# A change to a kernel

A Trainium2 kernel in raw Bass. Each change is traced through the code before it is run; then its result is given, and at the end why.

## The inputs

From the reference program:

~~~python
D_MODEL = 1024
BATCH = 1
SEQ = 512
DEPTH = 2
N_MIXERS = 2
N_RWKV = (DEPTH + N_MIXERS - 1) // N_MIXERS
N_MLA = DEPTH // N_MIXERS
NORM_EPS = 1e-6
RWKV_HEAD = 64
RWKV_HEADS = D_MODEL // RWKV_HEAD
DECAY_LORA = 64
ICLR_LORA = 64
VRES_LORA = 32
GATE_LORA = 160
GN_EPS = 64e-5
MLA_HEADS = 16
QK_NOPE = 64
QK_ROPE = 32
V_HEAD = 64
Q_LORA = 384
KV_LORA = 256
ROPE_THETA = 10000.0
Q_BLOCK = 128
N_EXPERTS = 16
EXPERT_FF = 1024
EC_CAPACITY = 2
kernel_name = 'hybrid_rwkv7_mla_ecmoe_encoder'
~~~

The reference program's inputs, by name, type and shape:

~~~text
x: float32 [1, 512, 1024]
positions: int32 [1, 512]
norm_mix_g: float32 [2, 1024]
norm_ffn_g: float32 [2, 1024]
rw_mu: float32 [1, 6, 1024]
rw_wr: float32 [1, 1024, 1024]
rw_wk: float32 [1, 1024, 1024]
rw_wv: float32 [1, 1024, 1024]
rw_wo: float32 [1, 1024, 1024]
rw_w0: float32 [1, 2, 1024]
rw_w1: float32 [1, 2, 1024, 64]
rw_w2: float32 [1, 2, 64, 1024]
rw_a0: float32 [1, 2, 1024]
rw_a1: float32 [1, 2, 1024, 64]
rw_a2: float32 [1, 2, 64, 1024]
rw_g1: float32 [1, 1024, 160]
rw_g2: float32 [1, 160, 1024]
rw_kk: float32 [1, 1024]
rw_ka: float32 [1, 1024]
rw_rk: float32 [1, 16, 64]
rw_gn_g: float32 [1, 1024]
rw_gn_b: float32 [1, 1024]
rw_v0: float32 [0, 1024]
rw_v1: float32 [0, 1024, 32]
rw_v2: float32 [0, 32, 1024]
mla_w_in: float32 [1, 1024, 672]
mla_q_norm_g: float32 [1, 384]
mla_kv_norm_g: float32 [1, 256]
mla_w_uq: float32 [1, 384, 1536]
mla_w_ukv: float32 [1, 256, 2048]
mla_q_head_g: float32 [1, 96]
mla_k_head_g: float32 [1, 96]
mla_w_o: float32 [1, 1024, 1024]
moe_router: float32 [2, 1024, 16]
moe_w_gate: float32 [2, 16, 1024, 1024]
moe_w_up: float32 [2, 16, 1024, 1024]
moe_w_down: float32 [2, 16, 1024, 1024]
~~~

## The kernel

This version passes the check below. Parts that the changes do not touch are left out, as marked.

~~~python
from contextlib import ExitStack
import numpy as np
import concourse.bass as bass
from concourse import mybir
F32 = mybir.dt.float32
I32 = mybir.dt.int32
ALU = mybir.AluOpType
ACT = mybir.ActivationFunctionType
AX = mybir.AxisListType.X
P = 128
D = 1024
S = 512
NT = S // P
ND = D // P
# ... lines 15 to 33 left out
NE = 16
FF = 1024
CAP = 2 * S // NE
NB = 8
# ... lines 38 to 42 left out
    def __init__(self, order, count=(0,) * NB):
        self.at, self.count = {}, list(count)
# ... lines 45 to 49 left out
def trunk(nc, a):
    with ExitStack() as ctx:
        sem = lambda name: ctx.enter_context(nc.semaphore(name))
        sb = lambda name, shape, dt=F32: ctx.enter_context(nc.sbuf_tensor(name, shape, dt))
        ARENA = 54 * 1024
        arena = sb("arena", [P, ARENA])
        ident = sb("ident", [P, P])
# ... lines 57 to 77 left out
        all_banks = ctx.enter_context(nc.psum_tensor("banks", [P, NB * 512], F32))
        ps = [all_banks[:, b * 512:(b + 1) * 512] for b in range(NB)]
# ... lines 80 to 84 left out
        x_sb = common(NT, D)
# ... lines 86 to 158 left out
        ssum = tiny(4)
# ... lines 160 to 165 left out
        h_tok = moe(NT, D)
        xeT = moe(ND, 2 * CAP)
# ... lines 168 to 176 left out
        aff = tiny(NT * (NE + 2)).rearrange("p (t e) -> p t e", t=NT)
        slot = tiny(NT * (NE + 2)).rearrange("p (t e) -> p t e", t=NT)
# ... lines 179 to 182 left out
        gain_ffn = fin(D)
        early_work, late_work = fin((NT - 1) * P), fin(P)
        early_top, late_top = fin(CAP), fin(CAP)
        limit, wide_limit = fin(2), fin(2, P)
        upto, every = fin(P), fin(P)
        above = fin(2, NT, NE)
        lgT, router_pad, sel, gcol = fin(S), fin(ND, 32), fin(NE), fin(ND)
        logit = fin(NT, NE)
        iota_i = fin(CAP).bitcast(I32)
        token_i = fin(NT).bitcast(I32)
# ... lines 193 to 233 left out
        full = [sem(f"bank_full{b}") for b in range(NB)]
        free = [sem(f"bank_free{b}") for b in range(NB)]
        sq_ready = sem("squares_summed")
        rstd_ready = sem("rstd_ready")
        h_ready = sem("h_ready")
# ... lines 239 to 260 left out
        x_ready = sem("x_ready")
        router_ready = sem("router_ready")
        logit_ready = sem("logit_ready")
        limit_ready = sem("limit_ready")
        aff_ready = sem("aff_ready")
        above_ready = sem("above_ready")
        iota_ready = sem("iota_ready")
# ... lines 268 to 289 left out
        norm_sems = banks + [sq_ready, rstd_ready, h_ready]
# ... lines 291 to 293 left out
        route_sems = banks + [sq_ready, rstd_ready, h_ready, x_ready, router_ready, logit_ready, limit_ready, aff_ready, above_ready, iota_ready]
# ... lines 295 to 349 left out
        def open_job(pe, jobs, name):
            b, n = jobs[name]
            if n > 1:
                pe.wait_ge(free[b], n - 1)
            return ps[b]
        def job_full(eng, jobs, name):
            b, n = jobs[name]
            eng.wait_ge(full[b], n)
            return ps[b]
        def job_read(eng, jobs, name):
            b, n = jobs[name]
            eng.wait_ge(free[b], n)
        def by_row(v):
            return v.rearrange("p (q k) -> p q k", k=4)
# ... lines 364 to 485 left out
        def prep_act(act, piece, jb, u):
# ... lines 487 to 489 left out
            if piece[0] == "k":
                b = job_full(act, jb, ("k", u))
                act.wait_ge(cols_ready, nth(jb, u))
                nc.scalar.activation(kraw, b[:, :], ACT.Square, scale=pc[:, V_KK:V_KK + 1]).then_inc(ksq_ready, 1)
# ... lines 494 to 570 left out
        def start_pe(pe):
            for t in range(NT):
                if t == 2:
                    pe.wait_ge(ld_vec, 16 * 8)
                    b = open_job(pe, pj, "cols")
                    nc.tensor.transpose(b[:, 0:V_N * ND], vec_rows[0:V_N * ND, :], ident[0:V_N * ND, 0:V_N * ND]).then_inc(full[pj["cols"][0]], 1)
                pe.wait_ge(h_ready, t + 1)
                for i in range(2):
# ... lines 579 to 581 left out
                    last.then_inc(full[pj[("tr", t, i)][0]], 1)
# ... lines 583 to 619 left out
            for k in range(ND):
                last = nc.tensor.matmul(b[k % 4 * 32:k % 4 * 32 + 32, :], g1_sb[:, k, P:GATE], xmix_g[:, k, :], start=(k < 4), stop=(k >= 4),
                                        skip_group_check=True)
# ... lines 623 to 628 left out
        def start_act(act):
            for t in range(NT):
                act.wait_ge(ld_x[t], 16)
                nc.scalar.activation(early_tok[:, t, :], x_sb[:, t, :], ACT.Square, accum_out=ssum[:, t:t + 1]).then_inc(sq_ready, 1)
            act.wait_ge(sq_ready, NT)
# ... lines 634 to 653 left out
        def start_pool(pool):
            masks_pool(pool)
            for t in range(NT):
                pool.wait_ge(sq_ready, t + 1)
                nc.gpsimd.tensor_scalar(ssum[:, t:t + 1], ssum[:, t:t + 1], 1.0 / D, NORM_EPS, ALU.mult, ALU.add)
                pool.drain()
                nc.gpsimd.tensor_tensor(rstd4[:, t:t + 1], ssum[:, t:t + 1], mhalf[:, 0:1], ALU.pow).then_inc(rstd_ready, 1)
# ... lines 661 to 666 left out
        def start_dve(dve):
            def normed(t):
# ... lines 669 to 671 left out
                nc.vector.scalar_tensor_tensor(h_rows[:, t, :], x_sb[:, t, :], rstd4[:, t:t + 1], gain_row,
                                               ALU.mult, ALU.mult).then_inc(h_ready, 1)
            def turned(t):
                b = job_full(dve, pj, ("tr", t, 1))
                nc.vector.tensor_copy(hT[:, 4:8, t * P:(t + 1) * P], b[:, :].rearrange("p (k s) -> p k s", k=4)).then_inc(free[pj[("tr", t, 1)][0]], 1)
# ... lines 677 to 796 left out
        def pairs_pe(pe):
            for u in range(NPAIR):
# ... lines 799 to 905 left out
                for m in range(NT):
                    for d in range(2):
                        for h in range(2):
                            last = nc.tensor.matmul(ps[4 + d][half[h], token(2 * m + d)], ktok[d][half[d], m, half[h]], vtok[half[d], m, half[h]],
                                                    start=(m == 0), stop=False, skip_group_check=True)
# ... lines 911 to 915 left out
                for m in range(NT):
                    for d in range(2):
                        for h in range(2):
                            p = 1 - d
                            nc.tensor.matmul(ps[4 + d][half[h], token(2 * m + p)], ktok[d][half[p], m, half[h]], vtok[half[p], m, half[h]],
                                             start=False, stop=False, skip_group_check=True)
# ... lines 922 to 932 left out
                for m in range(NT):
                    for d in range(2):
                        for h in range(2):
                            p = 1 - d
                            last = nc.tensor.matmul(ps[4 + d][half[h], token(2 * m + p)], LRB[d][half[p], h, m, 2, :], PQ[d][half[p], h, m, 1, :],
                                                    start=False, stop=False, skip_group_check=True)
# ... lines 939 to 943 left out
                for m in range(NT):
                    for d in range(2):
                        for h in range(2):
                            last = nc.tensor.matmul(ps[4 + d][half[h], token(2 * m + d)], LRB[d][half[d], h, m, 2, :], PQ[d][half[d], h, m, 1, :],
                                                    start=False, stop=False, skip_group_check=True)
# ... lines 949 to 959 left out
                def out_part(mv, st, first):
                    for m in range(NT):
                        for p in range(2):
                            for h in range(2):
                                last = nc.tensor.matmul(ys[h][half[p ^ h], token(m)], st(half[p], h, m), mv(half[p], h, m), start=(first and m == 0),
                                                        stop=False, skip_group_check=True)
                    return last
                def out_state(n):
                    for h in range(2):
                        for d, c in ((0, n), (1, NCH - 1 - n)):
                            last = nc.tensor.matmul(ys[h][half[c % 2 ^ h], token(c // 2)], ZM[d][half[h], c % 2, c // 2, 0, :],
                                                    states[half[h], d, n, :], start=False, stop=(n == NCH - 1), skip_group_check=True)
                        if n == NCH - 1:
                            last.then_inc(full[rj[("y", h, u)][0]], 1)
                for n in range(1, NCH):
                    for d in range(2):
                        pe.wait_ge(state_ready[d], (NCH - 1) * u + n)
                        c = (n, NCH - 1 - n)[d]
                        if n < NCH - 1:
                            for h in range(2):
                                last = nc.tensor.matmul(ps[4 + d][half[h], token(c)], ZM[d][half[h], c % 2, c // 2, 1, :], states[half[h], d, n, :],
                                                        start=False, stop=(n == NCH - 2), skip_group_check=True)
                            last.then_inc(chain_ready[d] if n < NCH - 2 else full[rj[("N", d, u)][0]], 1)
                    if n == 1:
                        nc.tensor.matmul(ps[rj[("g", u)][0]][:, :], g2b_sl[0:GATE - P, :], gate_b[0:GATE - P, :], start=False,
# ... lines 985 to 1005 left out
        def y_square(act, n):
            act.wait_ge(ycen_ready, n)
            nc.scalar.activation(ysq, ytok_flat, ACT.Square).then_inc(ysq_ready, 1)
        def y_feature(act, bank, n, pair):
            act.wait_ge(full[bank], n)
            nc.scalar.activation(ytok_flat, ps[bank][:, :], ACT.Identity, bias=cols[:, bass.ds(pair + V_GNB * ND, 1)],
# ... lines 1012 to 1015 left out
        def pairs_act(act):
            act.wait_ge(mix_ready, 6 * ND)
            for u in range(NPAIR):
                more = u < NPAIR - 1
                def turned(name, dst):
                    b = job_full(act, rj, (name, u))
                    nc.scalar.copy(dst, b[:, :] if len(dst.shape) == 2 else by_head(b[:, :])).then_inc(free[rj[(name, u)][0]], 1)
# ... lines 1023 to 1026 left out
                turned("vt", flat(vtok))
                turned_heads(0)
                turned("bt0", feature_major(LRB[0], 2))
                turned("kt0", flat(ktok[0]))
# ... lines 1031 to 1036 left out
                def keys_values():
                    b = rj[("x0", u)][0]
                    job_full(act, rj, ("x0", u))
                    for d in range(2):
                        for h in range(2):
                            last = nc.scalar.copy(AQ[d][:, h, :, 1, :], ps[b + h][:, d * NT * CH:(d + 1) * NT * CH].rearrange("p (m j) -> p m j", j=CH))
                    last.then_inc(free[b], 1)
                move_first(0)
                turned("bt1", feature_major(LRB[1], 2))
                turned("kt1", flat(ktok[1]))
# ... lines 1047 to 1083 left out
                for n in range(NCH - 1):
# ... lines 1085 to 1089 left out
                    last = nc.scalar.activation(states[:, 1, n + 1, :], ps[rj[("N", 1, u)][0]][:, token(c)], ACT.Identity,
# ... lines 1091 to 1116 left out
        def pairs_pool(pool):
            for u in range(NPAIR):
                for d in range(2):
# ... lines 1120 to 1122 left out
                    nc.gpsimd.tensor_tensor(unit, unit, bc(eye.unsqueeze(1), P, 2 * NT, CH), ALU.add)
                    pool.drain()
                    nc.gpsimd.tensor_tensor(first[d].rearrange("p h m j -> p (h m) j"), unit,
                                            bc(level_mask[:, LEVELS, :].unsqueeze(1), P, 2 * NT, CH), ALU.mult).then_inc(blocks_ready, 1)
# ... lines 1127 to 1129 left out
        def y_centre(dve):
            nc.vector.tensor_reduce(stat, y3, AX, ALU.add)
# ... lines 1132 to 1134 left out
            nc.vector.tensor_tensor(y3, y3, bc(stat.unsqueeze(2), P, 8, HEAD), ALU.subtract).then_inc(ycen_ready, 1)
        def y_variance(dve, n):
            dve.wait_ge(ysq_ready, n)
            nc.vector.tensor_reduce(stat2, ysq.rearrange("p (g v) -> p g v", v=HEAD), AX, ALU.add).then_inc(yvar_ready, 1)
        def y_scale(dve, n):
            dve.wait_ge(yrstd_ready, n)
            nc.vector.tensor_tensor(ysq.rearrange("p (g v) -> p g v", v=HEAD), y3, bc(rstd8.unsqueeze(2), P, 8, HEAD), ALU.mult).then_inc(ynorm_ready, 1)
# ... lines 1142 to 1153 left out
        def pairs_dve(dve):
            for u in range(NPAIR):
                more = u < NPAIR - 1
                def masked(kind, d, dst):
                    for h in range(2):
                        name = (kind, d, h, u)
                        b = job_full(dve, rj, name)
                        nc.vector.tensor_tensor(dst[:, h, :, 0:2, :].rearrange("p m a j -> p m (a j)"), b[:, :].rearrange("p (m x) -> p m x", m=NT),
                                                bc(strict_incl[d].rearrange("p a j -> p (a j)").unsqueeze(1), P, NT, P), ALU.mult).then_inc(free[rj[name][0]], 1)
# ... lines 1163 to 1186 left out
                def part_added(t, z):
                    b = job_full(dve, rj, ("part", t, z))
                    xs = x_sb[:, t, z * 512:(z + 1) * 512]
                    nc.vector.tensor_tensor(xs, xs, b[:, :], ALU.add).then_inc(free[rj[("part", t, z)][0]], 1)
                for lv in range(LEVELS):
# ... lines 1192 to 1196 left out
                    for d in range(2):
                        name = ("X", lv, d, u)
                        job_full(dve, rj, name)
                        nc.vector.tensor_tensor(Xm[d].rearrange("p (h m) j -> p h m j", h=2), two_banks(name).rearrange("p h (m j) -> p h m j", j=CH),
                                                bc(level_mask[:, lv, :].unsqueeze(1).unsqueeze(1), P, 2, NT, CH), ALU.mult).then_inc(free[rj[name][0]], 1)
# ... lines 1202 to 1231 left out
                for d in range(2):
                    for p in range(2):
                        name = ("ZM", d, p, u)
                        b = job_full(dve, rj, name)[:, :].rearrange("p (m a j) -> p m a j", m=NT, a=2)
                        nc.vector.tensor_tensor(ZM[d][:, p, :, 1, :], b[:, :, 1, :], bc(eye.unsqueeze(1), P, NT, CH), ALU.add)
                        nc.vector.tensor_tensor(ZM[d][:, p, :, 0, :], b[:, :, 0, :],
                                                AR[u % 2][d][:, 1, :, :].rearrange("p (m z) j -> p m z j", z=2)[:, :, p, :], ALU.add).then_inc(free[rj[name][0]], 1)
                for n in range(NCH - 1):
# ... lines 1240 to 1243 left out
                    nc.vector.tensor_scalar(states[:, 0, n + 1, :], ps[rj[("N", 0, u)][0]][:, token(n)], end_dec[u % 2][:, 0, n:n + 1], None,
# ... lines 1245 to 1251 left out
        def low_rank_loads(sp, pair):
            c = bass.ds(pair * P, P)
            sp.dma_start(w2_sl, a["rw_w2"][0].rearrange("e k n -> (e k) n")[:, c]).then_inc(ld_low, 16)
            for e in range(2):
                sp.dma_start(a2_sl[half[1 - e], :], a["rw_a2"][0, e][:, c]).then_inc(ld_low, 16)
        def pair_loads(sp, pair):
            for name in "rkv":
                projection_load(sp, name, pair)
            low_rank_loads(sp, pair)
        def gate_loads(sp, pair):
            c = bass.ds(pair * P, P)
            sp.dma_start(g2a_sl, a["rw_g2"][0][0:P, c]).then_inc(ld_gate, 16)
# ... lines 1264 to 1270 stand in the diff
            order += turns(t)
        ojs = [Jobs(order + routing(2, 3), rj.count)]
        order = []
        for t in range(NT):
            order += [(("out", t, z), (2 * t + z) % 4) for z in range(2)] + turns(t)
        FIRST_OUT_BANK = 7
        NORMED = (NT, 0)
        ojs += [Jobs([(name, FIRST_OUT_BANK if name == ("out", 0, 0) else bank) for name, bank in order + routing(0, 1)])]
        ojs[0].at[("out", *HELD)] = rj[("part", *HELD)]
        tile = lambda t: slice(t * P, (t + 1) * P)
        def out_pe(pe, n):
            oj = ojs[n]
            pe.wait_ge(ld_wo[n], 16)
            def out(t, z, ks=range(ND)):
                first = (EARLY if t < 2 else 0) if n == 0 else (ND - 1 if (t, z) == (0, 0) else 0)
                b = open_job(pe, oj, ("out", t, z)) if first in ks else ps[oj[("out", t, z)][0]]
                for k in ks:
                    last = nc.tensor.matmul(b[:, :], yT[n][:, k, tile(t)], wo_at[n][:, k, z * 512:(z + 1) * 512],
                                            start=(k == first and (n, t, z) != (1, 0, 0)), stop=(k == ND - 1),
# ... lines 1290 to 1311 stand in the diff
                    job_read(pe, oj, ("lg", t))
                    last = nc.tensor.matmul(b[:, t * NE:(t + 1) * NE], lgT[:, tile(t)], sel, start=True, stop=True)
                last.then_inc(full[oj[name][0]], 1)
            def by_expert(name, ts):
                b = open_job(pe, oj, name)
                for t in ts:
                    last = nc.tensor.transpose(b[0:NE, tile(t - ts[0])], aff[:, t, 0:NE], ident[:, :])
                last.then_inc(full[oj[name][0]], 1)
            if n == 0:
                out(2, 0, range(ND - 1))
                last_y_pe(pe)
                part_pe(pe, *HELD, EARLY)
# ... lines 1324 to 1330 left out
                turn_x(0)
                for z in range(2):
                    out(2, z, range(ND - 1, ND))
                logits(0)
                turn_x(1)
                out(3, 0, range(3))
                logits(1)
                turn_x(2)
            else:
                out(0, 0, range(NPAIR - 1, ND))
                out(0, 1)
                pe.wait_ge(router_ready, 1)
                for t in range(1, NT - 1):
                    out(t, 0)
                    turn_x(t - 1)
                    out(t, 1)
                    logits(t - 1)
                out(3, 0, range(3))
                turn_x(2)
            out(3, 0, range(3, 5))
            logits(2)
# ... lines 1352 to 1386 stand in the diff
            def scaled(t):
                act.wait_ge(h_ready, NORMED[n] + t + 1)
                nc.scalar.activation(h_tok[:, t, :], h_tok[:, t, :], ACT.Copy, scale=rstd4[:, t:t + 1]).then_inc(h_done[n], 1)
            def logits(t):
                b = job_full(act, oj, ("lg", t))
                nc.scalar.copy(lgT[:, tile(t)], b[:, 0:P]).then_inc(free[6 + t % 2], 1)
            def exponentials(name, ts, count):
                b = job_full(act, oj, name)
                act.wait_ge(logit_ready, count)
                for t in ts:
                    last = nc.scalar.activation(logit[:, t, :], b[:, t * NE:(t + 1) * NE], ACT.Exp, bias=rmax[:, t:t + 1], scale=rstd4[:, t:t + 1],
                                                accum_out=rsum_t[:, t:t + 1])
                last.then_inc(free[oj[name][0]], 1)
            if n == 0:
                square(0)
                square(1)
                turned(0)
                square(2)
                logits(0)
                scaled(0)
                turned(1)
                logits(1)
                scaled(1)
            else:
                square(0)
                for t in range(1, NT - 1):
                    turned(t - 1)
                    scaled(t - 1)
                    logits(t - 1)
# ... lines 1416 to 1430 stand in the diff
            pool.wait_ge(ld_gcol[layer], 16)
            nc.gpsimd.memset(router_pad[:, :, NE:32], 0.0)
            nc.gpsimd.tensor_tensor(router_pad[:, :, 0:NE], router_sb, gcol.unsqueeze(2).to_broadcast([P, ND, NE]), ALU.mult)
            nc.gpsimd.tensor_tensor(sel, ident[:, 0:NE], ident[:, 32:32 + NE], ALU.add)
            for g in (2, 3):
                pool.drain()
                nc.gpsimd.tensor_tensor(sel, sel, ident[:, 32 * g:32 * g + NE], ALU.add)
            nc.gpsimd.memset(every, 1.0)
            nc.gpsimd.memset(upto, 1.0)
            pool.drain().then_inc(router_ready, 1)
            nc.gpsimd.affine_select(out=upto, in_=upto, compare_op=ALU.is_ge, fill=0.0, base=0, pattern=[[1, P]], channel_multiplier=-1)
            pool.wait_ge(ld_gain[2 * layer + 1], 16)
            def inverse_root(t):
                pool.wait_ge(sq_ready, NORMED[layer] + t + 1)
# ... lines 1445 to 1466 stand in the diff
                dve.wait_ge(ld_x2, 16 * NT)
            def added(t, z):
                b = job_full(dve, oj, ("out", t, z))
                xs = x_sb[:, t, z * 512:(z + 1) * 512]
                nc.vector.tensor_tensor(xs, xs, b[:, :], ALU.add).then_inc(free[oj[("out", t, z)][0]], 1)
                if z:
                    dve.drain().then_inc(x_ready, 1)
            def turned(t):
                b = job_full(dve, oj, ("tr", t, 1))
                nc.vector.tensor_copy(hT[:, 4:8, tile(t)], b[:, :].rearrange("p (k s) -> p k s", k=4)).then_inc(free[5], 1)
            added(0, 0)
            added(0, 1)
            if n == 0:
                added(1, 0)
                added(1, 1)
                turned(0)
                added(2, 0)
                added(2, 1)
                turned(1)
            else:
                for t in range(1, NT - 1):
                    added(t, 0)
                    turned(t - 1)
                    added(t, 1)
            turned(2)
            def largest(t0, t1, name):
                b = job_full(dve, oj, name)
                span = slice(t0, t1)
                nc.vector.tensor_reduce(rmax[:, span], b[:, t0 * NE:t1 * NE].rearrange("p (t e) -> p t e", e=NE), AX, ALU.max)
# ... lines 1496 to 1498 left out
            def shares(t0, t1, name):
                job_read(dve, oj, name)
                span = slice(t0, t1)
                nc.vector.reciprocal(rsum_t[:, span], rsum_t[:, span])
                dve.drain()
                nc.vector.tensor_tensor(aff[:, span, 0:NE], logit[:, span, :], rsum_t[:, span].unsqueeze(2).to_broadcast([P, t1 - t0, NE]),
                                        ALU.mult).then_inc(aff_ready, 1)
            def listed(name, work):
                b = job_full(dve, oj, name)
                nc.vector.tensor_copy(work[0:NE, :], b[0:NE, 0:work.shape[-1]]).then_inc(free[oj[name][0]], 1)
                dve.drain()
            def early_round(r):
                top = early_top[0:NE, 8 * r:8 * r + 8]
                nc.vector.max(top, early_work[0:NE, :])
                dve.drain()
                nc.vector.match_replace(early_work[0:NE, :], top, early_work[0:NE, :], -1.0)
                dve.drain()
            largest(0, NT - 1, "sel_early")
# ... lines 1517 to 1542 stand in the diff
            v = a["x"][0].rearrange("(t p) d -> p t d", p=P)
            for t in ts:
                sp.dma_start(x_sb[:, t, :], v[:, t, :]).then_inc(s[t], 16)
        def load_gain(sp, n):
            layer, which = divmod(n, 2)
            g = a[("norm_mix_g", "norm_ffn_g")[which]][layer:layer + 1, :]
            sp.dma_start(gain_ffn if which else gain_row, g.to_broadcast([P, D])).then_inc(ld_gain[n], 16)
        def load_router(sp, layer):
            sp.dma_start(router_sb, a["moe_router"][layer].rearrange("(k p) n -> p k n", p=P)).then_inc(ld_router[layer], 16)
            sp.dma_start(gcol, a["norm_ffn_g"][layer].rearrange("(k p) -> p k", p=P), allow_slow_non_contiguous=True).then_inc(ld_gcol[layer], 16)
        def route_dve(dve, layer):
            oj = ojs[layer]
            merged = late_work[0:NE, 0:CAP]
            nc.vector.tensor_tensor(merged, early_top[0:NE, :], late_top[0:NE, ::-1], ALU.max)
# ... lines 1557 to 1579 stand in the diff
            dve.drain()
            nc.vector.tensor_tensor(slot[:, :, 0:NE], slot[:, :, 0:NE], logit, ALU.add)
            dve.drain().then_inc(routed[layer], 1)
            picks(dve, 0)
        def picks(dve, first):
            ranks = iota_s.unsqueeze(1).unsqueeze(1).to_broadcast([P, NT, 2, CAP])
            of = lambda v: v[:, :, first:first + 2].unsqueeze(3).to_broadcast([P, NT, 2, CAP])
            by_expert = lambda v: v.rearrange("p t (e c) -> p t e c", e=2)
            nc.vector.tensor_tensor(by_expert(pick), ranks, of(slot), ALU.is_equal).then_inc(pick_ready, 1)
        PAIRS = NE // 2
        COMB = [7, 5, 6, 7, 5, 6, 7, 5]
        LAST_COMB = [7, 2, 3, 4, 6, 5, 7, 2]
        add_at = lambda i, j: divmod(j, 2) if i < PAIRS - 1 else (j % NT, j // NT)
# ... lines 1593 to 1601 left out
        xjs = [Jobs(order, oj.count) for oj in ojs]
        h_dram = a["out"][0]
        FIRST_REFILL, COLUMNS = RING, CPP * PAIRS - 4
        PIECES = {FIRST_REFILL: [(0, slice(0, 2)), (1, slice(2, 4))], COLUMNS: [(2 + h, slice(4 * h, 4 * h + 4)) for h in range(2)]}
        for c in range(1, 4):
            PIECES[COLUMNS + c] = [(4 * c + q, slice(2 * q, 2 * q + 2)) for q in range(4)]
# ... lines 1608 to 1630 left out
        def gather_half_pe(pe, z, xj):
            b = open_job(pe, xj, ("x", 0, z))
            for t in range(NT):
                for k in range(4):
                    last = nc.tensor.matmul(b[:, k * P:(k + 1) * P], h_tok[:, t, (4 * z + k) * P:(4 * z + k + 1) * P], pick[:, t, :],
                                            start=(t == 0 and k == 0), stop=(t == NT - 1), skip_group_check=True)
            last.then_inc(full[z], 1)
        def combination_pe(pe, i, xj):
            b = open_job(pe, xj, ("comb", i))
            for t in range(NT):
                last = nc.tensor.transpose(b[:, t * P:(t + 1) * P], pick[:, t, :], ident[:, :])
            last.then_inc(full[2], 1)
        def gather_pe(pe, i, layer):
            xj = xjs[layer]
            pe.wait_ge(ld_rows[layer], 16 * i)
            for z in range(2):
                b = open_job(pe, xj, ("x", i, z))
                for k in range(4):
                    last = nc.tensor.transpose(b[:, k * P:(k + 1) * P], xe_tok[:, (4 * z + k) * P:(4 * z + k + 1) * P], ident[:, :])
                last.then_inc(full[z], 1)
            combination_pe(pe, i, xj)
        def moe_pe(pe, layer):
            xj = xjs[layer]
            gather_first_pe(pe, layer)
            for i in range(PAIRS):
                def chunk_into(name, c, st):
                    g = i * CPP + c
                    b = open_job(pe, xj, name) if c % 2 == 0 else ps[xj[name][0]]
                    for k in range(4):
                        arrived(pe, layer, g, k)
                        for z in range(2):
                            last = nc.tensor.matmul(b[z * CAP:(z + 1) * CAP, :], st[:, k, :],
# ... lines 1663 to 1667 left out
                def columns_into(z, e, ks):
                    name, g = ("columns", z, e), COLUMNS + 2 * z + e
                    b = open_job(pe, xj, name) if 0 in ks else ps[xj[name][0]]
                    for k in ks:
                        arrived(pe, layer, g, k)
                        for q in range(2):
                            last = nc.tensor.matmul(b[q * CAP:(q + 1) * CAP, 0:256], hidT[e][:, k, :],
# ... lines 1675 to 1686 left out
                def up_to_hidden(name, e, c):
                    for h in range(2):
# ... lines 1689 to 1692 left out
                        chunk_into(name, c + h, xeT[:, 4 * h:4 * h + 4, e * CAP:(e + 1) * CAP])
                def down(e, h):
                    chunk_into(("down", i, e), 8 + 2 * e + h, hidT[e][:, 4 * h:4 * h + 4, :])
                def turn_hidden(e):
                    pe.wait_ge(hid_ready, 2 * i + e + 1)
                    b = open_job(pe, xj, ("hid", i, e))
                    for k in range(4):
                        last = nc.tensor.transpose(b[:, k * P:(k + 1) * P], hid[e][:, k * P:(k + 1) * P], ident[:, :])
# ... lines 1701 to 1746 left out
        def moe_act(act, layer):
            xj = xjs[layer]
            for i in range(PAIRS):
                for z in range(2):
                    b = job_full(act, xj, ("x", i, z))
                    nc.scalar.copy(xeT[:, 4 * z:4 * z + 4, :].rearrange("p k s -> p (k s)"), b[:, :]).then_inc(free[z], 1)
                for e in range(2):
# ... lines 1754 to 1756 left out
                    nc.scalar.activation(hid[e].rearrange("p (k q) -> p q k", k=4), by_row(b[:, :]), ACT.Tanh, scale=0.5).then_inc(tanh_ready, 1)
# ... lines 1758 to 1761 left out
                if i == PAIRS - 1:
                    for z in range(2):
                        for e in range(2):
                            name = ("columns", z, e)
                            b = job_full(act, xj, name)
                            nc.scalar.copy(ye[e * CAP:(e + 1) * CAP, z * 512:z * 512 + 256], b[0:CAP, 0:256]).then_inc(free[xj[name][0]], 1)
                    continue
                for e in range(2):
                    b = job_full(act, xj, ("down", i, e))
                    for z in range(2):
                        nc.scalar.copy(ye[e * CAP:(e + 1) * CAP, z * 512:(z + 1) * 512], b[z * CAP:(z + 1) * CAP, :])
# ... lines 1773 to 1780 left out
        def moe_dve(dve, layer):
# ... lines 1782 to 1791 left out
            for i in range(PAIRS):
                b = job_full(dve, xj, ("comb", i))
                nc.vector.tensor_copy(combT, b[:, :]).then_inc(free[2], 1)
                for e in range(2):
                    dve.wait_ge(tanh_ready, 2 * i + e + 1)
                    own = hid[e].rearrange("p (k q) -> p q k", k=4)
                    nc.vector.scalar_tensor_tensor(own, own, 1.0, by_row(ps[3][:, :]), ALU.add, ALU.mult).then_inc(free[3], 1)
                    dve.drain()
                    b = job_full(dve, xj, ("up", i, e))
                    nc.vector.scalar_tensor_tensor(own, own, half_gate[:, e:e + 1], by_row(b[:, :]), ALU.mult, ALU.mult).then_inc(free[4], 1)
# ... lines 1802 to 1806 left out
                for j in range(8):
                    t, z = add_at(i, j)
                    for e in range(2) if i == PAIRS - 1 and t == 0 else ():
                        b = job_full(dve, xj, ("columns", z, e))
                        nc.vector.tensor_copy(ye[e * CAP:(e + 1) * CAP, z * 512 + 256:(z + 1) * 512], b[CAP:P, 0:256]).then_inc(column_half[layer], 1)
                    b = job_full(dve, xj, ("add", i, j))
                    xs = x_sb[:, t, z * 512:(z + 1) * 512]
                    nc.vector.tensor_tensor(xs, xs, b[:, :], ALU.add).then_inc(free[xj[("add", i, j)][0]], 1)
# ... lines 1815 to 1844 left out
        def load_experts(sp, layer):
# ... lines 1846 to 1850 left out
            def store_tokens(t):
                sp.wait_ge(h_done[layer], t + 1)
                sp.dma_start(rows[:, t, :], h_tok[:, t, :]).then_inc(h_stored[layer], 16)
            for t in range(NT - 1):
                store_tokens(t)
            job_full(sp, ojs[layer], ("out", NT - 1, 1))
# ... lines 1857 to 1869 left out
        order = [("cols", 7)] + [(("tr", 0, i), i) for i in range(2)] + [(("tr", 1, i), 2 + i) for i in range(2)]
        order += [(("c", 0, 0), 4), (("c", 0, 1), 6), (("tr", 2, 0), 0), (("tr", 2, 1), 1), (("c", 1, 0), 5), (("c", 1, 1), 6)]
        order += [(("cT", 0, 0), 7), (("cT", 0, 1), 0), (("tr", 3, 0), 2), (("tr", 3, 1), 3), (("c", 2, 0), 4), (("c", 2, 1), 6)]
# ... lines 1873 to 1875 left out
        mj = Jobs(order, xjs[0].count)
        by_block = lambda b: b[:, :].rearrange("p (k s) -> p k s", k=4)
        def mla_in_pe(pe):
            def turn_x(t):
                job_read(pe, xjs[0], ("add", PAIRS - 1, NT + t))
                for i in range(2):
                    b = open_job(pe, mj, ("tr", t, i))
                    for k in range(4):
                        last = nc.tensor.transpose(b[:, tile(k)], x_sb[:, t, tile(4 * i + k)], ident[:, :])
                    last.then_inc(full[mj[("tr", t, i)][0]], 1)
            def down(t):
                for i in range(2):
                    job_read(pe, mj, ("tr", t, i))
# ... lines 1889 to 1893 left out
            def turn_c(t):
                pe.wait_ge(cnorm_ready, t + 1)
                for i, js in enumerate((range(4), range(4, NC))):
                    b = open_job(pe, mj, ("cT", t, i))
                    for n, j in enumerate(js):
                        last = nc.tensor.transpose(b[:, tile(n)], c_tok[:, t, tile(j)], ident[:, :])
# ... lines 1900 to 1907 left out
            nc.tensor.transpose(b[:, 0:NC + ND], norm_rows[0:NC + ND, :], ident[0:NC + ND, 0:NC + ND]).then_inc(full[mj["cols"][0]], 1)
            turn_x(0)
            turn_x(1)
            pe.wait_ge(ld_win, 16)
            down(0)
            turn_x(2)
            down(1)
            turn_c(0)
            turn_x(3)
# ... lines 1917 to 1926 left out
        def mla_in_act(act):
            for t in range(NT):
                job_read(act, xjs[0], ("add", PAIRS - 1, NT + t))
                nc.scalar.activation(early_tok[:, t, :], x_sb[:, t, :], ACT.Square, accum_out=ssum[:, t:t + 1]).then_inc(x_squared, 1)
            for t in range(NT):
# ... lines 1932 to 1936 left out
                nc.scalar.activation(prob[0][:, t, 0:QL], c_tok[:, t, 0:QL], ACT.Square, accum_out=ss_c[:, t:t + 1])
                nc.scalar.activation(prob[1][:, t, 0:KVL], c_tok[:, t, QL:QL + KVL], ACT.Square, accum_out=ss_c[:, NT + t:NT + t + 1])
# ... lines 1939 to 1948 left out
        def mla_in_pool(pool):
# ... lines 1950 to 1955 left out
            for t in range(NT):
                pool.wait_ge(x_squared, t + 1)
                nc.gpsimd.tensor_scalar(ssum[:, t:t + 1], ssum[:, t:t + 1], 1.0 / D, NORM_EPS, ALU.mult, ALU.add)
                pool.drain()
                nc.gpsimd.tensor_tensor(rstd4[:, t:t + 1], ssum[:, t:t + 1], mhalf[:, 0:1], ALU.pow).then_inc(x_rstd, 1)
# ... lines 1961 to 1968 left out
        def mla_in_dve(dve):
            def gained(name, dst, at, n):
                b = job_full(dve, mj, name)
                nc.vector.tensor_tensor(dst, b[:, 0:n * P].rearrange("p (k s) -> p k s", k=n), norm_cols[:, at:at + n].unsqueeze(2).to_broadcast([P, n, P]),
                                        ALU.mult).then_inc(free[mj[name][0]], 1)
            def turned_x(t):
                for i in range(2):
                    gained(("tr", t, i), hT[:, 4 * i:4 * i + 4, tile(t)], NC + 4 * i, 4)
# ... lines 1977 to 1981 left out
            def turned_c(t):
                gained(("cT", t, 0), cT[:, 0:4, tile(t)], 0, 4)
                gained(("cT", t, 1), cT[:, 4:NC, tile(t)], 4, NC - 4)
# ... lines 1985 to 1993 left out
            nc.vector.tensor_tensor(red, pos_f.unsqueeze(2).to_broadcast([P, NT, HALF]), freq.unsqueeze(1).to_broadcast([P, NT, HALF]), ALU.mult)
# ... lines 1995 to 2065 left out
        def keys_act(act, jobs, u, v):
            if u > 0:
                act.wait_ge(full[jobs[("Tk", u - 1, 1)][0]], jobs[("Tk", u - 1, 1)][1])
            for z in range(2):
                b = job_full(act, jobs, ("kv", u, z))
                kv = b[:, :].rearrange("p (g c) -> p g c", g=4)
                nc.scalar.activation(k_sq[:, 4 * z:4 * z + 4, :], kv[:, :, 0:NOPE], ACT.Square).then_inc(keysq_ready, 1)
                nc.scalar.copy(k_tok[:, 4 * z:4 * z + 4, 0:NOPE], kv[:, :, 0:NOPE])
                nc.scalar.copy(v[:, 2 * z:2 * z + 2, :, :].rearrange("p t h v -> p (t h) v"), kv[:, :, NOPE:]).then_inc(free[jobs[("kv", u, z)][0]], 1)
        def queries_act(act, jobs, u):
            if u > 0:
                act.wait_ge(full[jobs[("Tq", u - 1, 1)][0]], jobs[("Tq", u - 1, 1)][1])
            for z in range(2):
                b = job_full(act, jobs, ("q", u, z))
                nc.scalar.activation(q_sq[:, 4 * z:4 * z + 4, :].rearrange("p g c -> p (g c)"), b[:, 0:4 * QK], ACT.Square).then_inc(qksq_ready, 1)
# ... lines 2081 to 2087 left out
        def keys_sum_dve(dve, u):
# ... lines 2089 to 2091 left out
            nc.vector.tensor_tensor(kss.rearrange("p (t h) -> p t h", h=2), kss.rearrange("p (t h) -> p t h", h=2),
                                    krope_ss.unsqueeze(2).to_broadcast([P, NT, 2]), ALU.add).then_inc(qkss_ready, 1)
# ... lines 2094 to 2113 left out
        def queries_dve(dve, jobs, u):
            dve.wait_ge(qksq_ready, 2 * u + 2)
            nc.vector.tensor_reduce(qss, q_sq, AX, ALU.add).then_inc(qkss_ready, 1)
# ... lines 2117 to 2149 left out
        def attn_pe(pe):
            for u in range(NPAIR):
                more = u < NPAIR - 1
                def first_out(ks):
                    for k in ks if not more else ():
# ... lines 2155 to 2158 left out
                        nc.tensor.matmul(ps[aj[("part", 0, 0)][0]][:, :], yT[1][:, k, tile(0)], wo_at[1][:, k, 0:512], start=(k == 0), stop=False,
                                         skip_group_check=True)
# ... lines 2161 to 2275 left out
        def _(pool):
# ... lines 2277 to 2279 left out
            nc.gpsimd.affine_select(out=ident[:, :], in_=ident[:, :], compare_op=ALU.not_equal, fill=1.0,
                                    base=0, pattern=[[-1, P]], channel_multiplier=1)
# ... lines 2282 to 2340 left out
        def _(sp):
# ... lines 2342 to 2355 left out
            sp.wait_ge(h_ready, NT)
# ... lines 2357 to 2403 left out
            for z, g in enumerate(("mla_q_head_g", "mla_k_head_g")):
                sp.dma_start(head_gain[:, z, :], a[g][0:1, :].to_broadcast([P, QK])).then_inc(ld_mla, 16)
# ... lines 2406 to 2423 left out
            for j in range(8):
# ... lines 2425 to 2427 left out
                sp.dma_start(o[:, t, c], x_sb[:, t, c]).then_inc(stored, 16)
# ... lines 2429 to 2446 left out
~~~

## The check

Each version is built for the chip and then run in the instruction-level simulator with its race detector on. The run must end, and the outputs must be finite and agree with the reference within bounds. A version can fail by a data race, a semaphore race, a deadlock, NaN or inf, wrong values, a read of memory that it has not written, or a refusal by the build. The simulator fills memory that was never written with NaN and refuses most reads of bytes that still belong to an earlier tile.

## Change 1, to the kernel above

~~~diff
--- before.py
+++ after.py
@@ -1264,7 +1264,7 @@
             sp.dma_start(g2b_sl[0:GATE - P, :], a["rw_g2"][0][P:GATE, c]).then_inc(ld_gate, 16)
         HELD = (1, 0)
         BEHIND_PAIRS = {(2, 0): 2, (2, 1): 3, (0, 0): 0, (0, 1): 1, (1, 1): 4, (3, 0): 0, (3, 1): 1}
-        routing = lambda a, b: [("sel_early", a), ("at_early", b), ("sel_late", a), ("at_late", b), ("limit", a), ("rank", b)]
+        routing = lambda a, b: [("sel_early", a), ("at_early", b), ("sel_late", a), ("at_late", b), ("limit", a), ("rank", b), ("count", a)]
         turns = lambda t: [(("tr", t, i), 4 + i) for i in range(2)] + [(("lg", t), 6 + t % 2)]
         order = [(("out", t, z), bank) for (t, z), bank in BEHIND_PAIRS.items()]
         for t in range(NT):
@@ -1290,22 +1290,27 @@
                                             skip_group_check=((n, t, z) in ((0, *HELD), (1, 0, 0))))
                 if ND - 1 in ks:
                     last.then_inc(full[oj[("out", t, z)][0]], 1)
+            def turn_half(t, i):
+                b = open_job(pe, oj, ("tr", t, i))
+                for k in range(4):
+                    last = nc.tensor.transpose(b[:, tile(k)], x_sb[:, t, tile(4 * i + k)], ident[:, :])
+                last.then_inc(full[4 + i], 1)
             def turn_x(t):
                 pe.wait_ge(x_ready, t + 1)
                 for i in range(2):
-                    b = open_job(pe, oj, ("tr", t, i))
-                    for k in range(4):
-                        last = nc.tensor.transpose(b[:, tile(k)], x_sb[:, t, tile(4 * i + k)], ident[:, :])
-                    last.then_inc(full[4 + i], 1)
-            def logits(t):
-                for i in range(2):
-                    job_read(pe, oj, ("tr", t, i))
-                b = open_job(pe, oj, ("lg", t))
-                for k in range(ND):
+                    turn_half(t, i)
+            def logits_half(t, i):
+                job_read(pe, oj, ("tr", t, i))
+                b = ps[oj[("lg", t)][0]] if i else open_job(pe, oj, ("lg", t))
+                for k in range(4 * i, 4 * i + 4):
                     g = slice(k % 4 * 32, k % 4 * 32 + 32)
                     last = nc.tensor.matmul(b[g, 0:P], router_pad[:, k, :], hT[:, k, tile(t)], start=(k < 4), stop=(k >= 4),
                                             skip_group_check=True)
-                last.then_inc(full[6 + t % 2], 1)
+                if i:
+                    last.then_inc(full[6 + t % 2], 1)
+            def logits(t):
+                for i in range(2):
+                    logits_half(t, i)
             def select(name, ts):
                 b = open_job(pe, oj, name)
                 for t in ts:
@@ -1352,35 +1357,40 @@
             out(3, 0, range(5, 7))
             select("sel_early", range(NT - 1))
             out(3, 0, range(7, ND))
-            out(3, 1, range(5))
+            out(3, 1, range(2))
             pe.wait_ge(aff_ready, 1)
             by_expert("at_early", range(NT - 1))
-            out(3, 1, range(5, ND))
-            turn_x(3)
-            logits(3)
+            out(3, 1, range(2, 4))
+            job_read(pe, oj, ("out", 3, 0))
+            turn_half(3, 0)
+            out(3, 1, range(4, ND))
+            logits_half(3, 0)
+            pe.wait_ge(x_ready, NT)
+            turn_half(3, 1)
+            logits_half(3, 1)
             select("sel_late", (3,))
             pe.wait_ge(aff_ready, 2)
             by_expert("at_late", (3,))
-            b = open_job(pe, oj, "limit")
-            pe.wait_ge(limit_ready, 1)
-            for i in range(2):
-                last = nc.tensor.transpose(b[:, i * NE:(i + 1) * NE], wide_limit[0:NE, i, :], ident[0:NE, 0:NE])
-            last.then_inc(full[oj["limit"][0]], 1)
+            def to_rows(name, i):
+                b = open_job(pe, oj, name)
+                pe.wait_ge(limit_ready, i + 1)
+                nc.tensor.transpose(b[:, 0:NE], wide_limit[0:NE, i, :], ident[0:NE, 0:NE]).then_inc(full[oj[name][0]], 1)
+            to_rows("limit", 0)
             b = open_job(pe, oj, "rank")
             pe.wait_ge(above_ready, 1)
             rank = b[:, 0:2 * NT * NE].rearrange("p (i t e) -> p i t e", i=2, t=NT)
-            for i in range(2):
-                nc.tensor.matmul(rank[:, i, :, :], upto, above[:, i, :, :], start=(i == 0), stop=False, skip_group_check=True)
-                for t in range(NT - 1):
-                    later = NT - 1 - t
-                    last = nc.tensor.matmul(rank[:, i, t + 1:NT, :], every, above[:, i, t:t + 1, :].to_broadcast([P, later, NE]),
-                                            start=False, stop=(i == 1 and t == NT - 2), skip_group_check=True)
+            nc.tensor.matmul(b[:, 0:2 * NT * NE], upto, above.rearrange("p i t e -> p (i t e)"), start=True, stop=False, skip_group_check=True)
+            for t in range(NT - 1):
+                last = nc.tensor.matmul(rank[:, :, t + 1:NT, :], every, above[:, :, t:t + 1, :].to_broadcast([P, 2, NT - 1 - t, NE]),
+                                        start=False, stop=(t == NT - 2), skip_group_check=True)
             last.then_inc(full[oj["rank"][0]], 1)
+            to_rows("count", 1)
         def out_act(act, n):
             oj = ojs[n]
             def square(t):
                 act.wait_ge(x_ready, t + 1)
-                nc.scalar.activation(h_tok[:, t, :], x_sb[:, t, :], ACT.Square, accum_out=ssum[:, t:t + 1]).then_inc(sq_ready, 1)
+                to = h_tok[:, t, :] if t < NT - 1 else xeT.rearrange("p k s -> p (k s)")
+                nc.scalar.activation(to, x_sb[:, t, :], ACT.Square, accum_out=ssum[:, t:t + 1]).then_inc(sq_ready, 1)
             def turned(t):
                 b = job_full(act, oj, ("tr", t, 0))
                 nc.scalar.copy(hT[:, 0:4, tile(t)], b[:, :].rearrange("p (k s) -> p k s", k=4)).then_inc(free[4], 1)
@@ -1416,15 +1426,12 @@
                     square(t)
             turned(2)
             logits(2)
-            if n == 1:
-                scaled(2)
             exponentials("sel_early", range(NT - 1), 1)
+            scaled(2)
+            turned(3)
             square(3)
-            turned(3)
             logits(3)
             exponentials("sel_late", (3,), 2)
-            if n == 0:
-                scaled(2)
             scaled(3)
         def out_pool(pool, layer):
             pool.wait_ge(ld_router[layer], 16)
@@ -1445,22 +1452,26 @@
                 nc.gpsimd.tensor_scalar(ssum[:, t:t + 1], ssum[:, t:t + 1], 1.0 / D, NORM_EPS, ALU.mult, ALU.add)
                 pool.drain()
                 nc.gpsimd.tensor_tensor(rstd4[:, t:t + 1], ssum[:, t:t + 1], mhalf[:, 0:1], ALU.pow).then_inc(rstd_ready, 1)
-            for t in range(NT):
-                if layer == 1 or t < NT - 1:
-                    inverse_root(t)
-                if layer == 0 and t == NT - 2:
-                    inverse_root(NT - 1)
-                if t == NT - 1:
-                    nc.gpsimd.iota(iota_i, [[1, CAP]], base=1, channel_multiplier=0)
-                    nc.gpsimd.iota(token_i, [[P, NT]], base=0, channel_multiplier=1)
-                    nc.gpsimd.memset(slot[:, :, NE:NE + 2], -1.0)
-                    nc.gpsimd.memset(aff[:, :, NE:NE + 2], 0.0)
-                    pool.drain().then_inc(iota_ready, 1)
+            def gained(t, h):
+                o = slice(h * 512, (h + 1) * 512)
+                nc.gpsimd.tensor_tensor(h_tok[:, t, o].rearrange("p (k q) -> p q k", k=4), by_row(x_sb[:, t, o]),
+                                        by_row(gain_ffn[:, o]), ALU.mult)
+            for t in range(NT - 1):
+                inverse_root(t)
                 for h in range(2):
-                    o = slice(h * 512, (h + 1) * 512)
-                    nc.gpsimd.tensor_tensor(h_tok[:, t, o].rearrange("p (k q) -> p q k", k=4), by_row(x_sb[:, t, o]),
-                                            by_row(gain_ffn[:, o]), ALU.mult)
+                    gained(t, h)
                 pool.drain().then_inc(h_ready, 1)
+            nc.gpsimd.iota(iota_i, [[1, CAP]], base=1, channel_multiplier=0)
+            nc.gpsimd.iota(token_i, [[P, NT]], base=0, channel_multiplier=1)
+            nc.gpsimd.memset(slot[:, :, NE:NE + 2], -1.0)
+            nc.gpsimd.memset(aff[:, :, NE:NE + 2], 0.0)
+            pool.drain().then_inc(iota_ready, 1)
+            job_read(pool, ojs[layer], ("out", NT - 1, 0))
+            gained(NT - 1, 0)
+            pool.wait_ge(x_ready, NT)
+            gained(NT - 1, 1)
+            pool.drain().then_inc(h_ready, 1)
+            inverse_root(NT - 1)
         def out_dve(dve, n):
             oj = ojs[n]
             if n == 0:
@@ -1517,26 +1528,24 @@
             shares(0, NT - 1, "sel_early")
             added(3, 0)
             listed("at_early", early_work)
-            for r in range(3):
+            for r in range(4):
                 early_round(r)
             added(3, 1)
-            early_round(3)
             turned(3)
             early_round(4)
             largest(3, NT, "sel_late")
             dve.sem_inc(hT_read[n], 1)
             shares(3, NT, "sel_late")
-            early_round(5)
             listed("at_late", late_work)
             for r in range(CAP // 8):
                 nc.vector.max(late_top[0:NE, 8 * r:8 * r + 8], late_work[0:NE, :])
-                if r < 2:
-                    nc.vector.max(early_top[0:NE, 8 * r + 48:8 * r + 56], early_work[0:NE, :])
+                if r < 3:
+                    nc.vector.max(early_top[0:NE, 8 * r + 40:8 * r + 48], early_work[0:NE, :])
                 dve.drain()
                 if r < CAP // 8 - 1:
                     nc.vector.match_replace(late_work[0:NE, :], late_top[0:NE, 8 * r:8 * r + 8], late_work[0:NE, :], -1.0)
-                if r < 1:
-                    nc.vector.match_replace(early_work[0:NE, :], early_top[0:NE, 48:56], early_work[0:NE, :], -1.0)
+                if r < 2:
+                    nc.vector.match_replace(early_work[0:NE, :], early_top[0:NE, 8 * r + 40:8 * r + 48], early_work[0:NE, :], -1.0)
                 dve.drain()
             route_dve(dve, n)
         def load_x(sp, s, ts=range(NT)):
@@ -1557,23 +1566,24 @@
             dve.drain()
             nc.vector.tensor_reduce(limit[0:NE, 0:1], merged, AX, ALU.min)
             dve.drain()
+            nc.vector.tensor_copy(wide_limit[0:NE, 0, :], limit[0:NE, 0:1].to_broadcast([NE, P])).then_inc(limit_ready, 1)
             nc.vector.tensor_scalar(early_work[0:NE, 0:CAP], merged, limit[0:NE, 0:1], None, ALU.is_gt)
-            dve.drain()
-            nc.vector.tensor_reduce(limit[0:NE, 1:2], early_work[0:NE, 0:CAP], AX, ALU.add)
-            dve.drain()
-            nc.vector.tensor_copy(wide_limit[0:NE, :, :], limit[0:NE, :].unsqueeze(2).to_broadcast([NE, 2, P])).then_inc(limit_ready, 1)
             dve.wait_ge(iota_ready, 1)
             nc.vector.tensor_copy(iota_s, iota_i)
+            dve.drain()
+            b = job_full(dve, oj, "limit")
+            per_expert = lambda v: v[:, 0:NE].unsqueeze(1).to_broadcast([P, NT, NE])
+            nc.vector.tensor_tensor(above[:, 0, :, :], aff[:, :, 0:NE], per_expert(b), ALU.is_gt)
+            nc.vector.tensor_tensor(above[:, 1, :, :], aff[:, :, 0:NE], per_expert(b), ALU.is_equal).then_inc(above_ready, 1)
+            nc.vector.tensor_reduce(limit[0:NE, 1:2], early_work[0:NE, 0:CAP], AX, ALU.add)
+            dve.drain().then_inc(free[oj["limit"][0]], 1)
+            nc.vector.tensor_copy(wide_limit[0:NE, 1, :], limit[0:NE, 1:2].to_broadcast([NE, P])).then_inc(limit_ready, 1)
             nc.vector.tensor_copy(row_cols[:, :, :, 0], token_i.unsqueeze(2).to_broadcast([P, NT, NE // 2]))
-            b = job_full(dve, oj, "limit")
-            per_expert = lambda i: b[:, i * NE:(i + 1) * NE].unsqueeze(1).to_broadcast([P, NT, NE])
-            nc.vector.tensor_tensor(above[:, 0, :, :], aff[:, :, 0:NE], per_expert(0), ALU.is_gt)
-            nc.vector.tensor_tensor(above[:, 1, :, :], aff[:, :, 0:NE], per_expert(0), ALU.is_equal).then_inc(above_ready, 1)
             nc.vector.tensor_copy(row_cols[:, :, :, 1:3], aff[:, :, 0:NE].rearrange("p t (i c) -> p t i c", c=2))
-            dve.drain()
-            nc.vector.tensor_tensor(logit, above[:, 1, :, :], per_expert(1), ALU.mult).then_inc(free[oj["limit"][0]], 1)
-            dve.drain()
             ranks = job_full(dve, oj, "rank")[:, 0:2 * NT * NE].rearrange("p (i t e) -> p i t e", i=2, t=NT)
+            b = job_full(dve, oj, "count")
+            nc.vector.tensor_tensor(logit, above[:, 1, :, :], per_expert(b), ALU.mult).then_inc(free[oj["count"][0]], 1)
+            dve.drain()
             nc.vector.tensor_tensor(above, above, ranks, ALU.mult).then_inc(free[oj["rank"][0]], 1)
             dve.drain()
             nc.vector.tensor_tensor(slot[:, :, 0:NE], above[:, 0, :, :], above[:, 1, :, :], ALU.add)
~~~

### Trace

1. The hunks in order.
   - `routing` gains `("count", a)`: bank 2 in layer 0, bank 0 in layer 1.
   - PE: `turn_x` and `logits` are split into halves (banks 4, 5, 6/7, `hT`, `x_sb`).
   - PE tail: `out(3, 1)` is cut into 2+2+4, with the first half turn of token 3 before the last part and its half logits and second half turn after it. "limit" and "count" become separate transposes, and the rank product becomes one 128-column matmul plus three.
   - ACT: `square(3)` writes `xeT`; `scaled(2)`, `turned(3)` and `square(3)` are reordered.
   - Pool: iota and memsets come before token 3. Token 3's gain follows the `out` reads, and `inverse_root(3)` comes last.
   - DVE: early rounds are 4+1, then three in the late loop. `route_dve` publishes the limit first and the count second.

2. Bank counts. On bank `a` the order is sel_early, sel_late, limit, count; on `b` it is at_early, at_late, rank. "count" waits for every earlier read of bank `a`, including limit's, which `dve.drain().then_inc(free[oj["limit"][0]], 1)` gives after both `above` writes. Count's own read gives one increment. `xjs = [Jobs(order, oj.count) for oj in ojs]` takes the larger count, so later jobs shift by one with it. In layer 1 the first gather's bank 0 therefore also waits for the count read. This is consistent.

3. Does the limit/rank/count exchange deadlock?
   - DVE writes `wide_limit[.,0]` and increments `limit_ready` to 1. It then waits `iota_ready` and full "limit".
   - PE's `to_rows("limit", 0)` waits for 1 and transposes [16,128] into [128,16].
   - DVE writes `above` and raises `above_ready`, reduces, drains and frees the limit bank, then writes `wide_limit[.,1]` and raises `limit_ready` to 2.
   - PE runs rank on `above_ready`, then count on 2. DVE waits for full rank, then full count. Nothing PE waits for lies behind a later DVE wait, so no cycle exists.

4. DVE hazards in that block.
   - `early_work` from `is_gt` is read by the reduce; the drain after `iota_s` lies between.
   - `limit[.,1:2]` is drained before its copy.
   - `above[:,1]` is read for `logit` after that same drain.
   - `logit` is drained before the slot add.
   - The in-place `above * ranks` overwrites what PE reads, but only after `job_full(dve, oj, "rank")`, which PE's last rank matmul raises. The Trainium skill's TensorE page says matmuls complete in program order, so the earlier reads are over.

5. Rank arithmetic. `above` is [P,2,4,16], contiguous, so 128 columns. The first matmul has `start=True`, writes all 128 columns and sets their bits. For t=0,1,2 the outputs are `rank[:, :, t+1:NT, :]` with 2x3x16, 2x2x16 and 2x1x16 elements, and the broadcast right sides match. `stop` falls at t=2. By the PSUM page, a matmul without `first_mm` adds where the bit is set, so the sums equal the old ones. `upto` is finished before `iota_ready`, which DVE waits on before it raises `above_ready`.

6. Early top list. Rounds 0..3 fill 0:32 and round 4 fills 32:40. In the late loop r=0,1,2 fill 40:48, 48:56 and 56:64. `match_replace` after r=0 and r=1 removes the slices just found, with drains between. That makes eight groups of 8, equal to CAP=64.

7. Token 3 on PE. `job_read(pe, oj, ("out", 3, 0))` waits for the increment carried by the DVE add itself. `turn_half(3, 0)` reads columns 0:512, which that add wrote, while the z=1 add writes 512:1024. Bank 4 needs `turned(2)` on ACT. `logits_half(3, 0)` waits for ACT's `turned(3)` and opens bank 7, which needs the read of lg 1. Each k<4 starts its own quadrant. The second half adds k=4..7 and raises `full[7]` once. `out(3, 1)` opens only at `range(2)`, and its last part contains ND-1; its bank is 1 (layer 0) or 3 (layer 1), while 4, 7 and at_early's bank (3 or 1) are others. No start clears its partial sum.

8. Is there a cycle PE -> ACT -> DVE/Pool?
   - ACT before `turned(3)` needs `logit_ready` 1, from DVE after sel_early, which PE has issued.
   - It also needs `h_ready` for token 2, which needs only `square(2)`.
   - DVE's `added(3, 1)` needs all of `out(3, 1)`, issued before `logits_half(3, 0)`. PE's wait for `x_ready` 4 follows.
   - DVE's `turned(3)` needs `turn_half(3, 1)`, issued right after.
   - `largest(3, NT)` needs `logits(3)` on ACT, behind `square(3)`, which needs only `x_ready` 4. No cycle.

9. Pool token 3. Its `gained(NT - 1, 0)` reads `x_sb` columns 0:512 after the add is counted, and `gained(NT - 1, 1)` runs after `x_ready` 4. Formerly `sq_ready` ordered ACT's junk write of `h_tok[3]` before Pool's write. That write now goes to `xeT`, so the dropped order is not needed. `xeT` holds 8*128 = 1024 elements, matching `x_sb[:, 3, :]`.

10. Is `rstd4[3]` ready for ACT? `h_ready` is now raised before `inverse_root(NT - 1)`, so `scaled(3)`'s own wait does not cover it. Before it, ACT runs `exponentials("sel_late", (3,), 2)`, which waits for `logit_ready` 2 and uses `rstd4[3]` as scale. The DVE lines that raise `logit_ready` are among those left out of `largest`. No other printed wait covered that exponential's scale before the change either, in layer 0 for instance `scaled(3)` came after it. The order thus hangs on the unseen lines. They compute `rmax`, used as the bias beside `scale=rstd4`, which must itself be scaled by rstd to be a maximum shift, so they need `rstd_ready`. Nothing printed contradicts this.

11. Earlier writes into reused memory. Pool now writes `h_tok[3]` half 0 and the iotas while `out(3, 1)` may still read `yT` and `wo_at`; formerly both followed `x_ready` 4. `h_tok[0..2]` and other `fin` buffers (`lgT`, `logit`, `early_work`) were already written in that span. The arena offsets are left out, so an overlap with `h_tok[3]`, the iotas or `xeT` cannot be shown or excluded. `xeT` is written only after `x_ready` 4, but during token 3's logits, which read `hT`; the same unseen offsets decide it. `xeT` is a `moe` allocation, used together with `h_tok`.

12. Pads. The memsets touch `aff[:, :, 16:18]` and `slot[:, :, 16:18]`, disjoint from DVE's 0:16. `iota_ready` still precedes DVE's reads of `iota_i` and `token_i`. `h_done` still counts tokens 0,1,2,3 in ACT order, so the stores match.

13. Weighing. No printed line yields a fault. The riskiest new access is ACT's read of `rstd4[3]` after the moved `inverse_root(NT - 1)`; the wait on `logit_ready` 2 in `exponentials` closes it if the maximum waits for rstd. Next comes the arena overlap of `h_tok[3]` and `xeT`. The forecast is a pass, with the remaining doubt on a data race.

Verdict before the run: it passes the check (chance of passing: 84 in 100).

### Result

The version passed the check. It also gave the right result on a Trainium2 chip.

## Why change 1 passed

A near version failed with a data race:

~~~text
RaceCondition: Single-core race (core 0)
READ(arena) without proper synchronization with prior op WRITE(arena) which is DVE instruction #820, but this READ is only synchronized with DVE instructions through #819.
Prior Instruction I-16055 : DVE TensorScalarPtr out=[dt.float32@arena_set+23552:[[55296, 16], [1, 64]]] in=[dt.float32@arena_set+23936:[[55296, 16], [1, 64]], dt.float32@arena_set+24192:[[55296, 16], [1, 1]]] op0=AluOpType.is_gt reverse0=False op1=AluOpType.bypass reverse1=False apply_transpose=False is_tensor_scalar_addr=False is_scalar_tensor_tensor=False is_tensor_tensor_scan=False negate_second_output=False 
[cut]
~~~

From that version to this one:

~~~diff
--- before.py
+++ after.py
@@ -1571,4 +1571,5 @@
             dve.wait_ge(iota_ready, 1)
             nc.vector.tensor_copy(iota_s, iota_i)
+            dve.drain()
             b = job_full(dve, oj, "limit")
             per_expert = lambda v: v[:, 0:NE].unsqueeze(1).to_broadcast([P, NT, NE])
~~~

The easiest place to break was `route_dve`. The old code drained directly after `tensor_scalar(early_work[0:NE, 0:CAP], merged, limit[0:NE, 0:1], None, ALU.is_gt)` and then reduced. The change moves the reduce behind the two `above` writes and drops that drain. What keeps the pair ordered now is the single `dve.drain()` after `nc.vector.tensor_copy(iota_s, iota_i)`.

The near version differs by that line alone. Its message names the write: an `is_gt` with output at 23552, 16 partitions by 64, which is `early_work`. The offsets agree: 23552 + 3\*128 = 23936 is `late_work` (`merged`), and 23936 + 128 + 64 + 64 = 24192 is `limit`. The message as printed cuts off the reader. In the printed code the only read of `early_work` between that write and the next drain is `tensor_reduce(limit[0:NE, 1:2], early_work[0:NE, 0:CAP], AX, ALU.add)`.

The rule comes from the message: program order on the Vector queue does not count as synchronization, even with the `iota_s` copy and two `tensor_tensor` between. The Trainium skill's VectorE page says a same-engine read after write is unsafe without a semaphore, but measured that one intervening Vector instruction removed the stale read. So the near version's harm on a chip is unclear and not run. The passing version also gave the right result on the chip.

The trace in hindsight. The forecast was right. Step 4 decided it: "the drain after `iota_s` lies between" names the exact pair and the exact line.

Step 8 has one false phrase: token 2's `h_ready` "needs only `square(2)`". Pool also stands behind `pool.wait_ge(ld_gain[2 * layer + 1], 16)`, the router and gain-column loads, and tokens 0 and 1. The finding of no cycle stands.

Step 10 rested on left-out lines: that DVE waits for the root before `logit_ready` 2 was inferred. Step 11 left the arena offsets open. The pass settles both for the checker: no race on `rstd4[3]`, `xeT` or the earlier `h_tok` write was reported. Step 13 ranked `rstd4[3]` as riskiest; the near run shows a break at step 4's place.

When a Vector reduce is moved away from its producer and the drain between them is dropped, check that some drain, or a semaphore wait that covers the producer, still separates the pair, since intervening Vector instructions do not satisfy the race detector.
